# A change to a kernel

A Trainium2 kernel in Tile for eight cores. Each change is traced through the code before it is run; then its result is given, and at the end why.

## The inputs

From the reference program:

~~~python
D_MODEL = 1024
BATCH = 1
SEQ = 1024
DEPTH = 2
HEAD_DIM = 64
BLOCK = 128
WINDOW = 128
GRID_W = 64
A_HEADS = 6
A_KV_HEADS = 2
B_HEADS = 6
B_KV_HEADS = 2
C_HEADS = 6
C_V_DIM = 2 * HEAD_DIM
X_HEADS = 4
MEM_LEN = 256
REL_HEADS = 6
REL_BUCKETS = 32
REL_MAX_DIST = 128
ROPE_THETA = 10000.0
EPS = 1e-6
NEG_INF = -1e30
N_EVEN = (DEPTH + 1) // 2
N_ODD = DEPTH // 2
EVEN_MIX = (A_HEADS + B_HEADS + X_HEADS) * HEAD_DIM
ODD_MIX = C_HEADS * C_V_DIM + X_HEADS * HEAD_DIM
EVEN_SPLITS = (A_HEADS * HEAD_DIM, A_KV_HEADS * HEAD_DIM, A_KV_HEADS * HEAD_DIM,
               B_HEADS * HEAD_DIM, B_KV_HEADS * HEAD_DIM, B_KV_HEADS * HEAD_DIM,
               X_HEADS * HEAD_DIM, EVEN_MIX)
ODD_SPLITS = (C_HEADS * HEAD_DIM, C_HEADS * HEAD_DIM, C_HEADS * HEAD_DIM, C_HEADS * HEAD_DIM,
              C_HEADS * C_V_DIM, X_HEADS * HEAD_DIM, ODD_MIX)
EVEN_IN = sum(EVEN_SPLITS)
ODD_IN = sum(ODD_SPLITS)
kernel_name = "hybrid_window_axial_diff_encoder"
def setup_float32(seed: int = 0) -> dict:
    key = jax.random.key(0)
    ks = jax.random.split(key, 21)
    f32 = jnp.float32
    nrm = lambda k, shape, s: jax.random.normal(k, shape, f32) * s
    gain = lambda k, shape: 1.0 + 0.02 * jax.random.normal(k, shape, f32)
    dinv = D_MODEL ** -0.5
    return {
        "x": nrm(ks[0], (BATCH, SEQ, D_MODEL), 1.0),
        "mem": nrm(ks[1], (BATCH, MEM_LEN, D_MODEL), 1.0),
        "rel_bias": nrm(ks[2], (REL_BUCKETS, REL_HEADS), 0.5),
        "mem_norm": gain(ks[3], (D_MODEL,)),
        "final_norm": gain(ks[4], (D_MODEL,)),
        "even_norm": gain(ks[5], (N_EVEN, D_MODEL)),
        "even_w_in": nrm(ks[6], (N_EVEN, D_MODEL, EVEN_IN), dinv),
        "even_sink": nrm(ks[7], (N_EVEN, A_HEADS), 1.0),
        "even_q_norm": gain(ks[8], (N_EVEN, HEAD_DIM)),
        "even_k_norm": gain(ks[9], (N_EVEN, HEAD_DIM)),
        "even_w_mem_kv": nrm(ks[10], (N_EVEN, D_MODEL, 2 * X_HEADS * HEAD_DIM), dinv),
        "even_w_out": nrm(ks[11], (N_EVEN, EVEN_MIX, D_MODEL), EVEN_MIX ** -0.5),
        "odd_norm": gain(ks[12], (N_ODD, D_MODEL)),
        "odd_w_in": nrm(ks[13], (N_ODD, D_MODEL, ODD_IN), dinv),
        "odd_lambda_q1": nrm(ks[14], (N_ODD, HEAD_DIM), 0.1),
        "odd_lambda_k1": nrm(ks[15], (N_ODD, HEAD_DIM), 0.1),
        "odd_lambda_q2": nrm(ks[16], (N_ODD, HEAD_DIM), 0.1),
        "odd_lambda_k2": nrm(ks[17], (N_ODD, HEAD_DIM), 0.1),
        "odd_subln": gain(ks[18], (N_ODD, C_V_DIM)),
        "odd_w_mem_kv": nrm(ks[19], (N_ODD, D_MODEL, 2 * X_HEADS * HEAD_DIM), dinv),
        "odd_w_out": nrm(ks[20], (N_ODD, ODD_MIX, D_MODEL), ODD_MIX ** -0.5),
    }
def setup_float32(seed=0):
    import zlib
    import numpy as np
    out = dict(_drawn_inputs(seed))
    spreads = {}
    factors = {'mem_norm': 8.0,
     'final_norm': 23.778,
     'even_norm': 8.0,
     'even_sink': 8.0,
     'even_q_norm': 8.0,
     'even_k_norm': 8.0,
     'odd_norm': 4.071,
     'odd_lambda_q1': 200.0,
     'odd_subln': 200.0}
    for name, (base, spread) in spreads.items():
        noise = np.random.default_rng([zlib.crc32(name.encode()), seed]).standard_normal(out[name].shape)
        drawn = base * np.exp(spread * noise) if base else spread * noise
        out[name] = __import__('jax').numpy.asarray(drawn.astype(out[name].dtype))
    for name, factor in factors.items():
        out[name] = (out[name] * factor).astype(out[name].dtype)
    return out
def setup_inputs():
    return {k: jnp.asarray(v).astype(jnp.bfloat16) for k, v in setup_float32(0).items()}
~~~

## The kernel

This version passes the check below.

~~~python
import math
from contextlib import ExitStack
import ml_dtypes
import numpy as np
import concourse.bass as bass
from concourse import dve_ops, mybir
F32 = mybir.dt.float32
BF16 = mybir.dt.bfloat16
F16 = mybir.dt.float16
ALU = mybir.AluOpType
ACTF = mybir.ActivationFunctionType
AX = mybir.AxisListType
PSUM = bass.MemoryType.PSUM
DRAM = bass.MemoryType.DRAM
NEG = -1e30
EPS = 1e-6
GROUPS = [list(range(8))]
LAM_INIT = 0.8 - 0.6 * math.exp(-0.3)
LINE = 2560
WL = 1664
def input_shard_spec():
    c8 = ("core_a", "core_b", "hbm")
    return {
        "x": (None, c8, None),
        "even_w_mem_kv": (None, None, c8),
        "odd_w_mem_kv": (None, None, c8),
    }
def _bucket(rel):
    n = np.abs(rel)
    nf = np.maximum(n, 1).astype(np.float32)
    large = 8 + (
        np.log(nf / np.float32(8)) / np.float32(math.log(16.0)) * np.float32(8)
    ).astype(np.int32)
    large = np.minimum(large, 15)
    return np.where(rel > 0, 16, 0) + np.where(n < 8, n, large)
def _onehot():
    m = np.zeros((33, LINE), np.float32)
    for x in range(2048):
        m[int(_bucket(np.array(1023 - x))), x] = 1.0
    for x in range(2048, 2560):
        rel = 255 - (x - 2048)
        row = int(_bucket(np.array(rel))) if abs(rel) <= 128 else 32
        m[row, x] = 1.0
    return m.astype(ml_dtypes.bfloat16)
def _rope():
    inv = 1.0 / (10000.0 ** (np.arange(0, 32, 2, dtype=np.float32) / 32))
    t = np.arange(1024)
    ang = np.concatenate(
        [(t // 64).astype(np.float32)[:, None] * inv, (t % 64).astype(np.float32)[:, None] * inv], -1
    )
    c, s = np.cos(ang).reshape(1024, 2, 1, 16), np.sin(ang).reshape(1024, 2, 1, 16)
    c = np.repeat(c, 2, axis=2).reshape(1024, 64)
    s = np.repeat(s, 2, axis=2).reshape(1024, 64)
    return np.concatenate([c, s], -1).astype(np.float32)
def kernel(tc, ins, outs):
    nc = tc.nc
    ET = mybir.EngineType
    with tc.manual_schedule(engines={ET.PE, ET.Activation, ET.DVE, ET.Pool, ET.SP}):
        _body(tc, nc, ins, outs[0])
def _body(tc, nc, ins, out):
    V, S, T, G = nc.vector, nc.scalar, nc.tensor, nc.gpsimd
    P = 128
    oh_d = nc.inline_tensor(_onehot(), "onehot_c")
    rope_d = nc.inline_tensor(_rope(), "rope_c")
    id_d = nc.inline_tensor(np.eye(128, dtype=np.float16), "ident_h")
    idb_d = nc.inline_tensor(np.eye(128).astype(ml_dtypes.bfloat16), "ident_b")
    vt = np.zeros((8, 2), np.float32)
    vt[0, 0] = NEG
    vt[7, 1] = NEG
    vt_d = nc.inline_tensor(vt, "valid_c")
    with ExitStack() as es:
        cp = es.enter_context(tc.tile_pool(name="cp", bufs=1))
        wp = es.enter_context(tc.tile_pool(name="wp", bufs=2))
        ps_s = es.enter_context(tc.tile_pool(name="ps_s", bufs=2, space=PSUM))
        ps_t = es.enter_context(tc.tile_pool(name="ps_t", bufs=2, space=PSUM))
        ps_o = es.enter_context(tc.tile_pool(name="ps_o", bufs=2, space=PSUM))
        dp = es.enter_context(tc.tile_pool(name="dp", bufs=1, space=DRAM))
        def ctile(shape, dt, name, tag=None):
            return cp.tile(shape, dt, name=name, tag=tag or name)
        def s_tile(shape=(128, 1024)):
            return ps_s.tile(list(shape), F32, name="s", tag="s")
        def t_tile(shape, dt):
            return ps_t.tile(list(shape), dt, name="t", tag="t")
        def o_tile(n=512):
            return ps_o.tile([128, n], F32, name="o", tag="o")
        ld = nc.sync.dma_start
        ev = ctile([128, 10, 768], F16, "ev", "eva")
        evm = ctile([128, 8, 384], F16, "evm", "evb")
        xb = ctile([128, 1024], BF16, "xb")
        idb = ctile([128, 128], BF16, "idb")
        idh = ctile([128, 128], F16, "idh")
        gn = ctile([16, 128], BF16, "gn")
        rope = ctile([128, 2, 64], F32, "rope")
        gqk = ctile([128, 2, 64], BF16, "gqk")
        oh = ctile([33, WL], BF16, "oh", "m1")
        tab = ctile([33, 6], BF16, "tab")
        vtt = ctile([128, 2], F32, "vtt")
        sink = ctile([128, 6], BF16, "sink")
        w0kv = ctile([128, 8, 512], BF16, "w0kv", "t8")
        w0q = ctile([128, 8, 1024], BF16, "w0q", "wq")
        w0g = ctile([128, 8, 1024], BF16, "w0g", "wg")
        mb = ctile([128, 2, 1024], BF16, "mb", "m3")
        wm = ctile([128, 8, 128], BF16, "wm")
        w0d = ins["even_w_in"][0, :, :].rearrange("(k p) c -> p k c", p=128)
        w1d = ins["odd_w_in"][0, :, :].rearrange("(k p) c -> p k c", p=128)
        def ldw(dst, o, src, a, b, step):
            for k in range(0, 8, step):
                ld(out=dst[:, k:k + step, o:o + b - a], in_=src[:, k:k + step, a:b])
        def send(cc, sem, dst, src):
            inc = cc.remote_dma_broadcast_einops(dst, src, remote_sem=sem, repeat="R p f -> S p R f")
            cc.wait_inc(sem, inc, acquire=[dst])
        ld(out=xb[:], in_=ins["x"][0, :, :])
        V.memset(tab[:], NEG)
        warm = ctile([128, 512], F16, "warm", "q32")
        V.memset(warm[:], 0.0)
        S.dma_start(out=idb[:], in_=idb_d[:, :])
        S.dma_start(out=gn[0:8, :], in_=ins["even_norm"][0, :].rearrange("(k p) -> k p", p=128))
        S.dma_start(out=tab[0:32, :], in_=ins["rel_bias"][:, :])
        mhalf = ctile([128, 16], F32, "mhalf")
        G.memset(mhalf[:], -0.5)
        G.dma_start(out=gn[8:16, :], in_=ins["mem_norm"][:].rearrange("(k p) -> k p", p=128))
        G.dma_start(out=idh[:], in_=id_d[:, :])
        G.dma_start(out=gqk[:, 0, :], in_=ins["even_q_norm"][0:1, :].to_broadcast([128, 64]))
        G.dma_start(out=gqk[:, 1, :], in_=ins["even_k_norm"][0:1, :].to_broadcast([128, 64]))
        G.memset(ev[:, 0, 0:384], 0.0)
        G.memset(ev[:, 9, 0:384], 0.0)
        ones = ctile([128, 128], F16, "ones")
        G.memset(ones[:], 1.0)
        es0 = es.enter_context(ExitStack())
        cc0 = es0.enter_context(
            tc.collective(replica_groups=GROUPS, shared_outs=[ev[:, 1:9, :], evm[:]], sems=2)
        )
        ld(out=oh[:, 1152:WL], in_=oh_d[:, 2048:LINE])
        ldw(w0kv, 256, w0d, 1024, 1280, 4)
        pid_s = nc.sync.partition_id()
        ld(out=rope[:].rearrange("p a b -> p (a b)"), in_=rope_d[bass.ds(pid_s * 128, 128), :])
        ldw(w0kv, 0, w0d, 384, 640, 4)
        ldw(w0q, 0, w0d, 0, 384, 4)
        wps = o_tile()
        def warm_pe(n, new=False):
            w = o_tile() if new else wps
            for _ in range(n):
                T.matmul(w[:], ones[:] if new else warm[:, 0:128], wo0[:, 0, 0:512] if new else warm[:], start=True, stop=True)
        def pow_mhalf(dst, src, w):
            G.tensor_tensor(dst, src, mhalf[:, 0:w], op=ALU.pow)
        def rsqrt_mean(dst, ss, n, w):
            V.tensor_scalar(dst, ss, 1.0 / n, EPS, op0=ALU.mult, op1=ALU.add)
            pow_mhalf(dst, dst, w)
        def sumsq(src, dst):
            junk = wp.tile([128, 1024], F16, name="junk", tag="e", bufs=4)
            S.activation(junk[:], src, ACTF.Square, accum_out=dst)
        def copy_out(eng, dst, src):
            if eng is S:
                S.activation(dst, src, ACTF.Copy)
            else:
                eng.tensor_copy(dst, src)
        warm_pe(4)
        ssx = ctile([128, 4], F32, "ssx")
        rx = ctile([128, 4], F32, "rx")
        rx8 = ctile([128, 2], F32, "rx8")
        sumsq(xb[:], ssx[:, 0:1])
        gT = ctile([128, 16], F32, "gT")
        tp = t_tile([128, 8, 128], BF16)
        for k in range(8):
            T.transpose(tp[:, k, :], xb[:, k * 128:(k + 1) * 128], idb[:])
        gp = t_tile([128, 16], BF16)
        T.transpose(gp[:], gn[:], idb[0:16, 0:16])
        V.tensor_copy(gT[:], gp[:])
        hi0 = ctile([128, 8, 128], F16, "hi0", "n1")
        lo0 = ctile([128, 8, 128], F16, "lo0", "n2")
        xT = ctile([128, 8, 128], BF16, "xT", "yT")
        V.tensor_copy(xT[:], tp[:])
        V.tensor_scalar(rx[:, 0:1], ssx[:, 0:1], 1.0 / 1024, EPS, op0=ALU.mult, op1=ALU.add)
        pow_mhalf(rx[:, 0:1], rx[:, 0:1], 1)
        for k in range(8):
            if k % 3 == 2:
                G.tensor_scalar(hi0[:, k, :], xT[:, k, :], gT[:, k:k + 1], None, op0=ALU.mult)
            else:
                S.activation(hi0[:, k, :], xT[:, k, :], ACTF.Copy, scale=gT[:, k:k + 1])
        line_sb = ctile([6, WL], BF16, "line_sb", "m2")
        line_d = dp.tile([6, 1152], BF16, name="line_d")
        lineA_d = dp.tile([6, 512], BF16, name="lineA_d")
        def bias_line(a, b, n):
            lp = o_tile()
            T.matmul(lp[0:6, 0:b - a], tab[:], oh[:, a:b], start=True, stop=True)
            copy_out(V if n else S, line_sb[:, a:b], lp[0:6, 0:b - a])
            warm_pe(n)
        bias_line(1152, WL, 3)
        ld(out=lineA_d[:], in_=line_sb[:, 1152:WL])
        ldw(w0q, 384, w0d, 640, 1024, 4)
        ldw(w0q, 768, w0d, 1280, 1536, 4)
        biasA = ctile([128, 6, 384], BF16, "biasA", "m6")
        lA_ap = lineA_d[:]
        ld(out=biasA[:], in_=bass.AP(lA_ap.tensor, lA_ap.offset, [[1, 128], [512, 6], [1, 384]]))
        ld(out=vtt[:], in_=vt_d[bass.ds(pid_s, 1), :].to_broadcast([128, 2]))
        ld(out=sink[:], in_=ins["even_sink"][0:1, :].to_broadcast([128, 6]))
        for k in range(8):
            V.scalar_tensor_tensor(
                lo0[:, k, :], xT[:, k, :], gT[:, k:k + 1], hi0[:, k, :], op0=ALU.mult, op1=ALU.subtract
            )
        V.tensor_scalar(rx8[:, 0:1], rx[:, 0:1], 0.125, None, op0=ALU.mult)
        V.tensor_scalar(rx8[:, 1:2], rx[:, 0:1], 0.5, None, op0=ALU.mult)
        rt = ctile([128, 2, 2, 64], F32, "rt")
        for qk in (1, 0):
            for cs in range(2):
                V.scalar_tensor_tensor(
                    rt[:, qk, cs, :], rope[:, cs, :], 0.125 if qk == 0 else 1.0, gqk[:, qk, :],
                    op0=ALU.mult, op1=ALU.mult,
                )
        pay = ctile([128, 768], F16, "pay")
        paym = ctile([128, 384], F16, "paym")
        def proj_hi(ps, w, a, b, klo):
            for k in range(8):
                T.matmul(ps[:, 0:b - a], hi0[:, k, :], w[:, k, a:b], start=(k == 0), stop=(k == 7 and klo == 0))
        def proj_lo(ps, w, a, klo):
            for k in range(8):
                T.matmul(ps[:, 0:klo], lo0[:, k, :], w[:, k, a:a + klo], start=False, stop=(k == 7))
        def rope_combine(dst, t1, t2):
            d = dst.rearrange("p h (s t q) -> p (h s) t q", s=2, t=2)
            a = t1.rearrange("p h (s t q) -> p (h s) t q", s=2, t=2)
            b = t2.rearrange("p h (s t q) -> p (h s) t q", s=2, t=2)
            V.tensor_tensor(d[:, :, 0, :], a[:, :, 0, :], b[:, :, 1, :], op=ALU.subtract)
            V.tensor_tensor(d[:, :, 1, :], b[:, :, 0, :], a[:, :, 1, :], op=ALU.add)
        kb = s_tile((128, 512))
        ka = s_tile((128, 512))
        k32 = ctile([128, 2, 64], F32, "k32")
        bk32 = ctile([128, 2, 64], F32, "bk32")
        rk32 = ctile([128, 2, 64], F32, "rk32")
        ssk = ctile([128, 2], F32, "ssk")
        rsk = ctile([128, 2], F32, "rsk")
        kt = ctile([128, 2, 2, 64], F32, "kt")
        kst = ctile([128, 4, 2, 64], F16, "kst")
        proj_hi(kb, w0kv, 256, 512, 128)
        proj_lo(kb, w0kv, 256, 128)
        S.activation(bk32[:], kb[:, 0:128], ACTF.Copy, scale=rx[:, 0:1])
        ksq = wp.tile([128, 1024], F32, name="ksq", tag="big", bufs=2)
        for h in range(2):
            S.activation(ksq[:, h * 64:h * 64 + 64], bk32[:, h, :], ACTF.Square, accum_out=ssk[:, h:h + 1])
        S.activation(pay[:, 640:768], kb[:, 128:256], ACTF.Copy, scale=rx[:, 0:1])
        proj_hi(ka, w0kv, 0, 256, 128)
        proj_lo(ka, w0kv, 0, 128)
        for cs in range(2):
            V.tensor_tensor(
                kt[:, cs, :, :], bk32[:], rt[:, 1, cs:cs + 1, :].to_broadcast([128, 2, 64]), op=ALU.mult
            )
        rope_combine(rk32[:], kt[:, 0, :, :], kt[:, 1, :, :])
        rsqrt_mean(rsk[:], ssk[:], 64, 2)
        S.activation(k32[:], ka[:, 0:128], ACTF.Copy, scale=rx[:, 0:1])
        S.activation(pay[:, 256:384], ka[:, 128:256], ACTF.Copy, scale=rx[:, 0:1])
        for h in range(2):
            V.tensor_scalar(kst[:, 2 + h, 0, :], rk32[:, h, :], rsk[:, h:h + 1], None, op0=ALU.mult)
            V.scalar_tensor_tensor(
                kst[:, 2 + h, 1, :], rk32[:, h, :], rsk[:, h:h + 1], kst[:, 2 + h, 0, :],
                op0=ALU.mult, op1=ALU.subtract,
            )
        V.tensor_copy(kst[:, 0:2, 0, :], k32[:])
        V.tensor_tensor(kst[:, 0:2, 1, :], k32[:], kst[:, 0:2, 0, :], op=ALU.subtract)
        def k_T(a, dst):
            tk = t_tile([128, 2, 128], F16)
            for i in range(2):
                T.transpose(tk[:, i, :], kst[:, a + i, :, :].rearrange("p a b -> p (a b)"), idh[:])
            V.tensor_copy(dst, tk[:].rearrange("p a b -> p (a b)"))
        qa = s_tile((128, 512))
        proj_hi(qa, w0q, 0, 384, 384)
        k_T(2, pay[:, 384:640])
        k_T(0, pay[:, 0:256])
        send(cc0, cc0.sems[0], ev[:, 1:9, :], pay[:])
        V.tensor_copy(mb[0:1, 0, 0:8], pay[0:1, 0:8])
        for t in range(2):
            ld(out=mb[:, t, :], in_=ins["mem"][0, t * 128:(t + 1) * 128, :])
        ld(out=oh[:, 0:1152], in_=oh_d[:, bass.ds(pid_s * 128, 1152)])
        ldw(w0g, 0, w0d, 1536, 2560, 1)
        ld(out=wm[:, :, 0:64], in_=ins["even_w_mem_kv"][0, :, :].rearrange("(k p) c -> p k c", p=128))
        ld(out=wm[:, :, 64:128], in_=ins["odd_w_mem_kv"][0, :, :].rearrange("(k p) c -> p k c", p=128))
        wo0 = ctile([128, 8, 1024], BF16, "wo0", "wo")
        wo0d = ins["even_w_out"][0, :, :].rearrange("(k p) c -> p k c", p=128)
        ldw(wo0, 0, wo0d, 0, 1024, 1)
        w1kv = ctile([128, 8, 1536], BF16, "w1kv", "w1kv")
        ldw(w1kv, 0, w1d, 768, 1536, 2)
        ldw(w1kv, 768, w1d, 1536, 2304, 2)
        g1 = ctile([128, 1024], BF16, "g1", "gx")
        ld(out=g1[:], in_=ins["odd_norm"][0:1, :].to_broadcast([128, 1024]))
        lv = ctile([128, 4, 64], BF16, "lv")
        for i, n in enumerate(("odd_lambda_q1", "odd_lambda_k1", "odd_lambda_q2", "odd_lambda_k2")):
            ld(out=lv[:, i, :], in_=ins[n][0:1, :].to_broadcast([128, 64]))
        sub = ctile([128, 128], BF16, "sub")
        ld(out=sub[:], in_=ins["odd_subln"][0:1, :].to_broadcast([128, 128]))
        w1q = ctile([128, 8, 1024], BF16, "w1q", "wq")
        ldw(w1q, 0, w1d, 0, 768, 2)
        ldw(w1q, 768, w1d, 2304, 2560, 4)
        w1g = ctile([128, 8, 1024], BF16, "w1g", "wg")
        ldw(w1g, 0, w1d, 2560, 3584, 1)
        proj_lo(qa, w0q, 0, 384)
        q32 = ctile([128, 6, 64], F32, "q32", "q32")
        bq32 = ctile([128, 6, 64], F32, "bq32")
        S.activation(q32[:], qa[:, 0:384], ACTF.Copy, scale=rx8[:, 0:1])
        qb = s_tile((128, 512))
        proj_hi(qb, w0q, 384, 768, 384)
        proj_lo(qb, w0q, 384, 384)
        S.activation(bq32[:], qb[:, 0:384], ACTF.Copy, scale=rx[:, 0:1])
        qT = ctile([128, 16, 2, 128], F16, "qT", "t8")
        def q_split(src, nh):
            qs = wp.tile([128, 6, 2, 2, 64], F16, name="qs", tag="qs", bufs=2)
            V.tensor_copy(qs[:, 0:nh, 0, 0, :], src)
            V.tensor_tensor(qs[:, 0:nh, 1, 0, :], src, qs[:, 0:nh, 0, 0, :], op=ALU.subtract)
            G.tensor_copy(qs[:, 0:nh, 0, 1, :], qs[:, 0:nh, 0, 0, :])
            G.tensor_copy(qs[:, 0:nh, 1, 1, :], qs[:, 0:nh, 1, 0, :])
            return qs
        def q_T(qs, a, n, h0, eng):
            tq = t_tile([128, n, 2, 128], F16)
            for j in range(n):
                for hl in range(2):
                    T.transpose(tq[:, j, hl, :], qs[:, a + j, hl, :, :].rearrange("p a b -> p (a b)"), idh[:])
            copy_out(eng, qT[:, h0:h0 + n, :, :], tq[:])
        pid_v = nc.vector.partition_id()
        qsA = q_split(q32[:], 6)
        V.tensor_scalar(biasA[:, :, 256:384], biasA[:, :, 256:384], vtt[:, 0:1], None, op0=ALU.add)
        V.tensor_scalar(biasA[:, :, 0:128], biasA[:, :, 0:128], vtt[:, 1:2], None, op0=ALU.add)
        xp = s_tile((128, 512))
        proj_hi(xp, w0q, 768, 1024, 256)
        proj_lo(xp, w0q, 768, 256)
        xq32 = ctile([128, 4, 64], F32, "xq32")
        S.activation(xq32[:], xp[:, 0:256], ACTF.Copy, scale=rx8[:, 0:1])
        ssq = ctile([128, 6], F32, "ssq")
        rsq = ctile([128, 6], F32, "rsq")
        sqj = ctile([128, 6, 64], F32, "sqj")
        V.tensor_tensor(sqj[:], bq32[:], bq32[:], op=ALU.mult)
        V.tensor_reduce(ssq[:], sqj[:], axis=AX.X, op=ALU.add)
        rsqrt_mean(rsq[:], ssq[:], 64, 6)
        t1 = ctile([128, 6, 64], F32, "t1", "sqj")
        t2 = ctile([128, 6, 64], F32, "t2", "t2")
        V.tensor_tensor(t1[:], bq32[:], rt[:, 0, 0:1, :].to_broadcast([128, 6, 64]), op=ALU.mult)
        V.tensor_tensor(t2[:], bq32[:], rt[:, 0, 1:2, :].to_broadcast([128, 6, 64]), op=ALU.mult)
        bqr = ctile([128, 6, 64], F32, "bqr", "q32")
        rope_combine(bqr[:], t1[:], t2[:])
        q_T(qsA, 0, 3, 0, S)
        q_T(qsA, 3, 3, 3, S)
        mT = ctile([128, 8, 256], BF16, "mT", "m4")
        tms = [None, None]
        def mem_T(kk):
            tms[kk] = t_tile([128, 4, 256], BF16)
            for k in range(4):
                for t in range(2):
                    c = (kk * 4 + k) * 128
                    T.transpose(tms[kk][:, k, t * 128:(t + 1) * 128], mb[:, t, c:c + 128], idb[:])
        def mem_copy(kk):
            S.activation(mT[:, kk * 4:kk * 4 + 4, :], tms[kk][:], ACTF.Copy)
        nsink = ctile([128, 6], F32, "nsink")
        V.tensor_scalar(nsink[:], sink[:], -1.0, None, op0=ALU.mult)
        y0 = ctile([128, 1024], F16, "y0", "n3")
        def exp_rows(dst, src, nm, l, scale=1.0):
            S.activation(dst, src, ACTF.Exp, bias=nm, scale=scale, accum_out=l)
        def e_tile():
            return wp.tile([128, 1024], F16, name="e", tag="e", bufs=4)
        def et_tile():
            return wp.tile([128, 8, 128], F16, name="et", tag="et", bufs=3)
        def probs_T(e, nt, eng):
            tt = t_tile([128, 8, 128], F16)
            for t in range(nt):
                T.transpose(tt[:, t, :], e[:, t * 128:(t + 1) * 128], idh[:])
            et = et_tile()
            copy_out(eng, et[:, 0:nt, :], tt[:, 0:nt, :])
            return et
        def run_units(units, lag_t, lag_pv, after=()):
            n = len(units)
            st = [None] * n
            after = dict(after)
            for i in range(n + lag_pv):
                if i < n:
                    st[i] = units[i][0]()
                if 0 <= i - lag_t < n:
                    j = i - lag_t
                    st[j] = units[j][1](st[j])
                if 0 <= i - lag_pv < n:
                    j = i - lag_pv
                    units[j][2](st[j])
                if i in after:
                    after[i]()
        def nothing(st=None):
            return st
        def scale_gate(yt, o, r, sg, yc, nh):
            n = nh * 64
            tmp = wp.tile([128, 6, 64], F32, name="ftmp", tag="ftmp", bufs=1)
            V.tensor_tensor(
                tmp[:, 0:nh, :], o[:, 0:n].rearrange("p (h c) -> p h c", h=nh),
                r.unsqueeze(2).to_broadcast([128, nh, 64]), op=ALU.mult,
            )
            G.tensor_tensor(
                yt[:, yc:yc + n], tmp[:, 0:nh, :].rearrange("p h c -> p (h c)"), sg[:, yc:yc + n], op=ALU.mult
            )
        def gate_unit(hT, wf, rhalf, sg):
            def s():
                gps = s_tile()
                for j in range(2):
                    for k in range(8):
                        T.matmul(
                            gps[:, j * 512:(j + 1) * 512], hT[:, k, :], wf()[:, k, j * 512:j * 512 + 512],
                            start=(k == 0), stop=(k == 7),
                        )
                th = wp.tile([128, 1024], F32, name="th", tag="big", bufs=2)
                S.activation(th[:], gps[:], ACTF.Tanh, scale=rhalf)
                zr = wp.tile([128, 1024], F32, name="zr", tag="big", bufs=2)
                S.activation(zr[:], gps[:], ACTF.Copy, scale=rhalf)
                return th, zr
            def stt(x):
                V.scalar_tensor_tensor(sg[:], x[0][:], 1.0, x[1][:], op0=ALU.add, op1=ALU.mult)
            return s, stt
        def cross_unit(qTf, mkTf, mvf, sg, yt, k=None):
            lx = wp.tile([128, 4], F32, name="xl", tag="xl")
            def s():
                xs = s_tile((128, 4, 256))
                for h in range(4):
                    terms = qTf(h)
                    for i, lh in enumerate(terms):
                        T.matmul(xs[:, h, :], lh, mkTf(h), start=(i == 0), stop=(i == len(terms) - 1))
                mx = wp.tile([128, 4], F32, name="xmx", tag="xmx")
                V.tensor_reduce(mx[:], xs[:], axis=AX.X, op=ALU.max, negate=True)
                return xs, mx
            def ex(x):
                xs, mx = x
                e = e_tile()
                for h in range(4):
                    exp_rows(e[:, h * 256:(h + 1) * 256], xs[:, h, :], mx[:, h:h + 1], lx[:, h:h + 1])
                return e
            def t(e):
                return probs_T(e, 8, S)
            def pv(et):
                o = o_tile()
                for h in range(4):
                    for t in range(2):
                        T.matmul(
                            o[:, h * 64:h * 64 + 64], et[:, h * 2 + t, :], mvf(h, t), start=(t == 0), stop=(t == 1)
                        )
                V.reciprocal(lx[:], lx[:])
                if k is not None:
                    V.tensor_scalar(lx[:], lx[:], k, None, op0=ALU.mult)
                scale_gate(yt, o, lx[:], sg, 768, 4)
            return s, ex, t, pv
        win = ctile([128, 3, 384], F16, "win", "m5")
        sg0 = ctile([128, 1024], F32, "sg0", "m4")
        nmA = ctile([128, 6], F32, "nmA")
        lA = ctile([128, 6], F32, "lA")
        seA = ctile([128, 6], F32, "seA")
        oA = [None]
        def a_unit(hp):
            a = hp * 2
            def s():
                sp = s_tile((128, 2, 512))
                for j in range(2):
                    h = a + j
                    kv = h // 3
                    for hl in range(2):
                        T.matmul(
                            sp[:, j, 0:384], qT[:, h, hl, :], win[:, :, kv * 128:(kv + 1) * 128],
                            start=(hl == 0), stop=(hl == 1),
                        )
                sa = wp.tile([128, 2, 384], F32, name="sa", tag="big", bufs=2)
                for j in range(2):
                    h = a + j
                    V.tensor_tensor_reduce(
                        sa[:, j, :], sp[:, j, 0:384], biasA[:, h, ::-1], -1.0, 3e38, ALU.add, ALU.min, nmA[:, h:h + 1]
                    )
                V.tensor_tensor(nmA[:, a:a + 2], nmA[:, a:a + 2], nsink[:, a:a + 2], op=ALU.min)
                return sa
            def ex(sa):
                e = e_tile()
                for j in range(2):
                    h = a + j
                    exp_rows(e[:, j * 384:(j + 1) * 384], sa[:, j, :], nmA[:, h:h + 1], lA[:, h:h + 1], scale=-1.0)
                return e
            def t(e):
                return probs_T(e, 6, V)
            def pv(et):
                if hp == 0:
                    oA[0] = o_tile()
                o = oA[0]
                for j in range(2):
                    h = a + j
                    kv = h // 3
                    for t in range(3):
                        T.matmul(
                            o[:, h * 64:h * 64 + 64], et[:, j * 3 + t, :], win[:, t, 256 + kv * 64:320 + kv * 64],
                            start=(t == 0), stop=(t == 2),
                        )
            return s, ex, t, pv
        nmB = ctile([128, 6], F32, "nmB")
        lB = ctile([128, 6], F32, "lB")
        oB = [None] * 3
        def b_unit(h):
            kv = h // 3
            def s():
                sp = s_tile()
                for j in range(2):
                    for hl in range(2):
                        T.matmul(
                            sp[:, j * 512:(j + 1) * 512], qT[:, 6 + h, hl, :],
                            ev[:, 1 + 4 * j:5 + 4 * j, 384 + kv * 128:512 + kv * 128],
                            start=(hl == 0), stop=(hl == 1),
                        )
                V.tensor_reduce(nmB[:, h:h + 1], sp[:], axis=AX.X, op=ALU.max, negate=True)
                return sp
            def ex(sp):
                e = e_tile()
                exp_rows(e[:], sp[:], nmB[:, h:h + 1], lB[:, h:h + 1])
                return e
            def t(e):
                return probs_T(e, 8, S if h in (1, 3) else V)
            def pv(et):
                p = h // 2
                if h % 2 == 0:
                    oB[p] = o_tile()
                o = oB[p]
                for t in range(8):
                    T.matmul(
                        o[:, (h % 2) * 64:(h % 2) * 64 + 64], et[:, t, :], ev[:, 1 + t, 640 + kv * 64:704 + kv * 64],
                        start=(t == 0), stop=(t == 7),
                    )
                if h % 2:
                    V.reciprocal(lB[:, h - 1:h + 1], lB[:, h - 1:h + 1])
                    if p < 2:
                        scale_gate(y0, o, lB[:, h - 1:h + 1], sg0, 384 + p * 128, 2)
                    else:
                        for q in range(2):
                            c = 640 + q * 64
                            V.scalar_tensor_tensor(
                                y0[:, c:c + 64], o[:, q * 64:q * 64 + 64], lB[:, 4 + q:5 + q], sg0[:, c:c + 64],
                                op0=ALU.mult, op1=ALU.mult,
                            )
            return s, ex, t, pv
        qT1 = ctile([128, 16, 128], F16, "qT1", "m6")
        mkT0 = ctile([128, 4, 256], F16, "mkT0", "wm")
        mkT1 = ctile([128, 2, 256], F16, "mkT1", "kt")
        mk1n = ctile([128, 2, 4, 64], F16, "mk1n", "kst")
        mv1 = ctile([128, 4, 128], F16, "mv1", "xq32")
        def mem_keys():
            G.tensor_copy(
                mk1n[:].rearrange("p t h c -> p h t c"),
                evm[:, 0:4, 256:384].rearrange("p h (t c) -> p h t c", t=2),
            )
            G.tensor_copy(mv1[:], evm[:, 4:8, 256:384])
            G.memset(qT1[:], 0.0)
            tmk = t_tile([128, 4, 256], F16)
            for h in range(4):
                for t in range(2):
                    T.transpose(tmk[:, h, t * 128:(t + 1) * 128], evm[:, h, t * 128:t * 128 + 128], idh[:])
            V.tensor_copy(mkT0[:], tmk[:])
        def mem_keys1():
            tmk1 = t_tile([128, 2, 256], F16)
            for pr in range(2):
                for t in range(2):
                    T.transpose(
                        tmk1[:, pr, t * 128:(t + 1) * 128],
                        mk1n[:, t, 2 * pr:2 * pr + 2, :].rearrange("p a b -> p (a b)"), idh[:],
                    )
            S.activation(mkT1[:], tmk1[:], ACTF.Copy)
        ys = [y0, None]
        yT0 = ctile([128, 8, 128], F16, "yT0", "yT")
        yTs = [yT0, None]
        def chunk_T(i, a, b, eng):
            dt, ident = (F16, idh) if i == 0 else (BF16, idb)
            ty = t_tile([128, b - a, 128], dt)
            for k in range(a, b):
                T.transpose(ty[:, k - a, :], ys[i][:, k * 128:(k + 1) * 128], ident[:])
            copy_out(eng, yTs[i][:, a:b, :], ty[:])
        pps = [None, None]
        def out_mm(i, wo, ks, js=(0, 1), start=False, stop=False):
            for j in js:
                if start:
                    pps[j] = s_tile((128, 512))
                for k in ks:
                    T.matmul(
                        pps[j][:], yTs[i][:, k, :], wo[:, k, j * 512:(j + 1) * 512],
                        start=(start and k == ks[0]), stop=(stop and k == ks[-1]),
                    )
        xu0 = cross_unit(
            lambda h: [qT[:, 12 + h, 0, :], qT[:, 12 + h, 1, :]],
            lambda h: mkT0[:, h, :],
            lambda h, t: evm[:, 4 + h, t * 128:t * 128 + 64],
            sg0, y0,
        )
        au = [a_unit(h) for h in range(3)]
        V.tensor_copy(win[:], ev[:, bass.ds(pid_v, 3), 0:384])
        ea0 = au[0][0]()
        mem_T(0)
        mem_copy(0)
        ea0 = au[0][1](ea0)
        V.tensor_tensor(bqr[:], bqr[:], rsq[:].unsqueeze(2).to_broadcast([128, 6, 64]), op=ALU.mult)
        qsB = q_split(bqr[:], 6)
        mem_T(1)
        mem_copy(1)
        ea1 = au[1][0]()
        ea1 = au[1][1](ea1)
        for t in range(2):
            sumsq(mb[:, t, :], ssx[:, 1 + t:2 + t])
        ta0 = au[0][2](ea0)
        q_T(qsB, 0, 3, 6, V)
        q_T(qsB, 3, 3, 9, V)
        ea2 = au[2][0]()
        ea2 = au[2][1](ea2)
        V.tensor_tensor(seA[:], nmA[:], nsink[:], op=ALU.subtract)
        S.activation(seA[:], seA[:], ACTF.Exp)
        rsqrt_mean(rx[:, 1:3], ssx[:, 1:3], 1024, 2)
        bias_line(0, 512, 0)
        bias_line(512, 1024, 0)
        ta1 = au[1][2](ea1)
        qsX = q_split(xq32[:], 4)
        hm = ctile([128, 2, 8, 256], F16, "hm", "t12")
        for k in range(8):
            S.activation(hm[:, 0, k, :], mT[:, k, :], ACTF.Copy, scale=gT[:, 8 + k:9 + k])
            V.scalar_tensor_tensor(
                hm[:, 1, k, :], mT[:, k, :], gT[:, 8 + k:9 + k], hm[:, 0, k, :], op0=ALU.mult, op1=ALU.subtract
            )
        V.tensor_tensor(lA[:], lA[:], seA[:], op=ALU.add)
        V.reciprocal(lA[:], lA[:])
        gu = gate_unit(hi0, lambda: w0g, rx8[:, 1:2], sg0)
        gs = gu[0]()
        bias_line(1024, 1152, 0)
        ld(out=line_d[:], in_=line_sb[:, 0:1152])
        biasN = ctile([128, 6, 1024], BF16, "biasN", "t12")
        la = line_d[:]
        for h in range(6):
            ld(
                out=biasN[:, h, :],
                in_=bass.AP(la.tensor, la.offset + h * 1152, [[1, 128], [1, 1024]]),
            )
        au[0][3](ta0)
        au[1][3](ta1)
        bu = [b_unit(h) for h in range(6)]
        st = [None] * 7
        st[0] = bu[0][0]()
        st[0] = bu[0][1](st[0])
        gu[1](gs)
        ta2 = au[2][2](ea2)
        q_T(qsX, 0, 4, 12, V)
        m32 = ctile([128, 2, 128], F32, "m32", "n3")
        mp = o_tile(256)
        for t in range(2):
            for hl in range(2):
                for k in range(8):
                    T.matmul(
                        mp[:, t * 128:(t + 1) * 128], hm[:, hl, k, t * 128:(t + 1) * 128], wm[:, k, :],
                        start=(hl == 0 and k == 0), stop=(hl == 1 and k == 7),
                    )
        for t in range(2):
            S.activation(m32[:, t, :], mp[:, t * 128:(t + 1) * 128], ACTF.Copy, scale=rx[:, 1 + t:2 + t])
        st[1] = bu[1][0]()
        au[2][3](ta2)
        scale_gate(y0, oA[0], lA[:], sg0, 0, 6)
        pm0 = paym[:, 0:256].rearrange("p (t a c) -> p t a c", t=2, a=2)
        V.tensor_copy(pm0[:, :, 0, :], m32[:, :, 0:64])
        V.tensor_tensor(pm0[:, :, 1, :], m32[:, :, 0:64], pm0[:, :, 0, :], op=ALU.subtract)
        V.tensor_copy(paym[:, 256:384].rearrange("p (t c) -> p t c", t=2), m32[:, :, 64:128])
        send(cc0, cc0.sems[1], evm[:], paym[:])
        es0.close()
        lprod = ctile([128, 2, 64], F32, "lprod")
        lsum = ctile([128, 2], F32, "lsum")
        lexp = ctile([128, 2], F32, "lexp")
        lam = ctile([128, 4], F32, "lam")
        lmi = ctile([128, 1], mybir.dt.int32, "lmi")
        diag1 = ctile([128, 128], F16, "diag1")
        gsub = ctile([128, 128], F32, "gsub")
        def lam_a():
            for i in range(2):
                V.tensor_tensor(lprod[:, i, :], lv[:, 2 * i, :], lv[:, 2 * i + 1, :], op=ALU.mult)
            V.tensor_reduce(lsum[:], lprod[:], axis=AX.X, op=ALU.add)
            S.activation(lexp[:], lsum[:], ACTF.Exp)
        def lam_b():
            V.scalar_tensor_tensor(lam[:, 0:1], lexp[:, 0:1], LAM_INIT, lexp[:, 1:2], op0=ALU.add, op1=ALU.subtract)
            V.scalar_tensor_tensor(lam[:, 1:2], lam[:, 0:1], -1.0, lam[:, 0:1], op0=ALU.mult, op1=ALU.max)
            V.tensor_scalar(lam[:, 1:2], lam[:, 1:2], 1.0, None, op0=ALU.max)
            V.tensor_scalar(
                lmi[:], lam[:, 1:2].bitcast(mybir.dt.int32), 0x7F800000, None, op0=ALU.bitwise_and
            )
            V.reciprocal(lam[:, 1:2], lmi[:].bitcast(F32))
            V.scalar_tensor_tensor(lam[:, 2:3], lam[:, 0:1], -1.0, lam[:, 1:2], op0=ALU.mult, op1=ALU.mult)
            V.scalar_tensor_tensor(lam[:, 3:4], lam[:, 1:2], EPS, lam[:, 1:2], op0=ALU.mult, op1=ALU.mult)
            V.tensor_scalar(diag1[:], idh[:], lam[:, 1:2], None, op0=ALU.mult)
            V.tensor_scalar(gsub[:], sub[:], 1.0 - LAM_INIT, None, op0=ALU.mult)
        un = [bu[0], bu[1], bu[2], bu[3], bu[4], xu0, bu[5]]
        def sm(i):
            st[i] = un[i][0]()
        def ex(i):
            st[i] = un[i][1](st[i])
        def tr(i):
            st[i] = un[i][2](st[i])
        def pv(i):
            un[i][3](st[i])
        ex(1)
        sm(2)
        tr(0)
        ex(2)
        sm(3)
        tr(1)
        pv(0)
        ex(3)
        sm(4)
        tr(2)
        chunk_T(0, 0, 3, V)
        pv(1)
        ex(4)
        mem_keys()
        sm(5)
        tr(3)
        pv(2)
        ex(5)
        sm(6)
        tr(4)
        pv(3)
        chunk_T(0, 3, 4, S)
        ex(6)
        tr(5)
        pv(4)
        pv(5)
        chunk_T(0, 4, 5, S)
        tr(6)
        out_mm(0, wo0, [0, 1, 2, 3, 4], start=True)
        pv(6)
        chunk_T(0, 6, 8, S)
        out_mm(0, wo0, [6, 7])
        chunk_T(0, 5, 6, V)
        out_mm(0, wo0, [5], stop=True)
        mem_keys1()
        warm_pe(6, True)
        pay1k = ctile([128, 768], F16, "pay1k", "pay")
        pay1v = ctile([128, 768], F16, "pay1v", "m2")
        ev1k = ctile([128, 8, 768], F16, "ev1k", "eva")
        ev1v = ctile([128, 8, 768], F16, "ev1v", "evb")
        es1 = es.enter_context(ExitStack())
        cc1 = es1.enter_context(tc.collective(replica_groups=GROUPS, shared_outs=[ev1k[:], ev1v[:]], sems=2))
        x1 = ctile([128, 1024], F32, "x1", "m3")
        h1 = ctile([128, 1024], F16, "h1", "n2")
        hT1 = ctile([128, 8, 128], F16, "hT1", "n1")
        ss1 = ctile([128, 4], F32, "ss1")
        r1 = ctile([128, 4], F32, "r1")
        rd = ctile([128, 2, 128], F16, "rd")
        rbc = ctile([128, 128], F32, "rbc")
        def half(t, j):
            return t[:, j * 512:(j + 1) * 512]
        def add_sq(xout, xin, i, j):
            V.tensor_tensor(half(xout, j), pps[j][:], half(xin, j), op=ALU.add)
            junk = wp.tile([128, 1024], F16, name="junk", tag="e", bufs=4)
            S.activation(junk[:, 0:512], half(xout, j), ACTF.Square, accum_out=ss1[:, 2 * i + j:2 * i + j + 1])
        def x_rsqrt(i):
            V.tensor_tensor(ss1[:, 2 * i:2 * i + 1], ss1[:, 2 * i:2 * i + 1], ss1[:, 2 * i + 1:2 * i + 2], op=ALU.add)
            rsqrt_mean(r1[:, 2 * i:2 * i + 1], ss1[:, 2 * i:2 * i + 1], 1024, 1)
        add_sq(x1, xb, 0, 0)
        G.tensor_tensor(half(h1, 0), half(x1, 0), half(g1, 0), op=ALU.mult)
        add_sq(x1, xb, 0, 1)
        V.tensor_tensor(half(h1, 1), half(x1, 1), half(g1, 1), op=ALU.mult)
        for j in range(2):
            th1 = t_tile([128, 4, 128], F16)
            for k in range(4):
                T.transpose(th1[:, k, :], h1[:, (4 * j + k) * 128:(4 * j + k + 1) * 128], idh[:])
            copy_out(S if j else V, hT1[:, 4 * j:4 * j + 4, :], th1[:])
        x_rsqrt(0)
        V.tensor_scalar(r1[:, 1:2], r1[:, 0:1], 0.5, None, op0=ALU.mult)
        V.tensor_scalar(rd[:, 0, :], idh[:], r1[:, 0:1], None, op0=ALU.mult)
        V.scalar_tensor_tensor(rd[:, 1, :], idh[:], r1[:, 0:1], rd[:, 0, :], op0=ALU.mult, op1=ALU.subtract)
        def proj1_T(ps, w, o, blocks):
            for i in blocks:
                for k in range(8):
                    T.matmul(
                        ps[:, i * 128:(i + 1) * 128], w[:, k, o + i * 128:o + (i + 1) * 128], hT1[:, k, :],
                        start=(k == 0), stop=(k == 7),
                    )
        kp = [s_tile((128, 512)) for _ in range(2)]
        proj1_T(kp[0], w1kv, 0, range(3))
        rps = t_tile([128, 128], F32)
        for i in range(2):
            T.matmul(rps[:], ones[:], rd[:, i, :], start=(i == 0), stop=(i == 1))
        S.activation(rbc[:], rps[:], ACTF.Copy)
        lam_a()
        proj1_T(kp[1], w1kv, 384, range(3))
        for j in range(2):
            V.tensor_tensor(
                pay1k[:, j * 384:(j + 1) * 384].rearrange("p (a b) -> p a b", a=3),
                kp[j][:, 0:384].rearrange("p (a b) -> p a b", a=3),
                rbc[:].unsqueeze(1).to_broadcast([128, 3, 128]), op=ALU.mult,
            )
        send(cc1, cc1.sems[0], ev1k[:], pay1k[:])
        lam_b()
        for j in range(2):
            vp = s_tile((128, 512))
            for k in range(8):
                T.matmul(
                    vp[:, 0:384], hT1[:, k, :], w1kv[:, k, 768 + j * 384:768 + (j + 1) * 384],
                    start=(k == 0), stop=(k == 7),
                )
            S.activation(pay1v[:, j * 384:(j + 1) * 384], vp[:, 0:384], ACTF.Copy, scale=r1[:, 0:1])
        send(cc1, cc1.sems[1], ev1v[:], pay1v[:])
        es1.close()
        evo = ctile([128, 8, 1024], BF16, "evo", "w1kv")
        es2 = es.enter_context(ExitStack())
        cc2 = es2.enter_context(tc.collective(replica_groups=GROUPS, shared_outs=[evo[:]], sems=1))
        gf = ctile([128, 1024], BF16, "gf", "gx")
        ld(out=gf[:], in_=ins["final_norm"][:].unsqueeze(0).to_broadcast([128, 1024]))
        wo1 = ctile([128, 8, 1024], BF16, "wo1", "wo")
        S.activation(wo1[0:1, 0, 0:8], pay1v[0:1, 384:392], ACTF.Copy)
        wo1d = ins["odd_w_out"][0, :, :].rearrange("(k p) c -> p k c", p=128)
        ldw(wo1, 0, wo1d, 0, 1024, 1)
        qd = qT1[:].rearrange("p (a b) q -> p a b q", b=2)
        for j in range(2):
            qp = s_tile((128, 512))
            proj1_T(qp, w1q, j * 512, range(4))
            for b in range(2):
                p0 = b * 64
                V.scalar_tensor_tensor(
                    qd[p0:p0 + 64, 4 * j:4 * j + 4, b, :],
                    qp[p0:p0 + 64, :].rearrange("p (a q) -> p a q", a=4), 0.125,
                    rbc[p0:p0 + 64, :].unsqueeze(1).to_broadcast([64, 4, 128]), op0=ALU.mult, op1=ALU.mult,
                )
        sg1 = ctile([128, 1024], F32, "sg1", "m5")
        y1 = ctile([128, 1024], BF16, "y1", "n3")
        yT1 = ctile([128, 8, 128], BF16, "yT1", "yT")
        ys[1], yTs[1] = y1, yT1
        th1 = ctile([128, 1024], F32, "th1", "m4")
        def gate_half(j):
            gps = o_tile()
            for k in range(8):
                T.matmul(gps[:], hT1[:, k, :], w1g[:, k, j * 512:(j + 1) * 512], start=(k == 0), stop=(k == 7))
            S.activation(half(th1, j), gps[:], ACTF.Tanh, scale=r1[:, 1:2])
            return gps
        def gate_stt(j, gps):
            V.scalar_tensor_tensor(half(sg1, j), half(th1, j), 1.0, gps[:], op0=ALU.add, op1=ALU.mult)
            a, n = (0, 4) if j == 0 else (512, 2)
            s3 = sg1[:, a:a + n * 128].rearrange("p (h e) -> p h e", h=n)
            G.tensor_tensor(s3, s3, gsub[:].unsqueeze(1).to_broadcast([128, n, 128]), op=ALU.mult)
        xu1 = cross_unit(
            lambda h: [qT1[:, 12 + h, :]],
            lambda h: mkT1[:, h // 2, :],
            lambda h, t: mv1[:, h, t * 64:t * 64 + 64],
            sg1, y1, r1[:, 1:2],
        )
        nmC = ctile([128, 12], F32, "nmC")
        lC = ctile([128, 12], F32, "lC")
        cC = ctile([128, 6], F32, "cC")
        elC = ctile([128, 6], F32, "elC")
        ssC = ctile([128, 6], F32, "ssC")
        rvC = ctile([128, 6], F32, "rvC")
        oC = [None] * 6
        def c_unit(h):
            def s(i):
                j12 = i * 6 + h
                sp = s_tile()
                for j in range(2):
                    T.matmul(
                        sp[:, j * 512:(j + 1) * 512], qT1[:, j12, :],
                        ev1k[:, 4 * j:4 * j + 4, (j12 // 2) * 128:(j12 // 2 + 1) * 128],
                        start=True, stop=True,
                    )
                sb = wp.tile([128, 1024], F32, name="sb", tag="big", bufs=2)
                V.tensor_tensor_reduce(
                    sb[:], sp[:], biasN[:, h, ::-1], -1.0, 3e38, ALU.add, ALU.min, nmC[:, j12:j12 + 1]
                )
                return e_tile(), sb, j12
            def ex(x):
                e, sb, j12 = x
                exp_rows(e[:], sb[:], nmC[:, j12:j12 + 1], lC[:, j12:j12 + 1], scale=-1.0)
            def diag(es_):
                l1, l2 = lC[:, h:h + 1], lC[:, 6 + h:7 + h]
                E = V if h == 5 else G
                V.reciprocal(cC[:, h:h + 1], l2)
                E.tensor_tensor(cC[:, h:h + 1], cC[:, h:h + 1], l1, op=ALU.mult)
                d2 = wp.tile([128, 128], F16, name="d2", tag="d2")
                E.tensor_scalar(d2[:], idh[:], cC[:, h:h + 1], lam[:, 2:3], op0=ALU.mult, op1=ALU.mult)
                G.tensor_tensor(elC[:, h:h + 1], l1, l1, op=ALU.mult)
                G.tensor_scalar(elC[:, h:h + 1], elC[:, h:h + 1], lam[:, 3:4], None, op0=ALU.mult)
                return d2
            def t_half(es_, d2, et, half):
                tt = t_tile([128, 4, 128], F32)
                for t in range(4):
                    c = (half * 4 + t) * 128
                    T.matmul(tt[:, t, :], es_[0][0][:, c:c + 128], diag1[:], start=True, stop=False)
                    T.matmul(tt[:, t, :], es_[1][0][:, c:c + 128], d2[:], start=False, stop=True)
                copy_out(S if half == 0 else V, et[:, half * 4:half * 4 + 4, :], tt[:])
            def pv(et):
                oC[h] = o_tile(128)
                o = oC[h][:]
                for t in range(8):
                    T.matmul(
                        o, et[:, t, :], ev1v[:, t, h * 128:(h + 1) * 128], start=(t == 0), stop=(t == 7)
                    )
                sqj1 = wp.tile([128, 128], F32, name="sqj1", tag="sqj1")
                S.activation(sqj1[:], o, ACTF.Square, accum_out=ssC[:, h:h + 1])
            def fin():
                rv = rvC[:, h:h + 1]
                G.tensor_scalar(rv, ssC[:, h:h + 1], 1.0 / 128, elC[:, h:h + 1], op0=ALU.mult, op1=ALU.add)
                pow_mhalf(rv, rv, 1)
                G.tensor_tensor(rv, rv, r1[:, 1:2], op=ALU.mult)
            def fin_y():
                c = h * 128
                V.scalar_tensor_tensor(
                    y1[:, c:c + 128], oC[h][:], rvC[:, h:h + 1], sg1[:, c:c + 128],
                    op0=ALU.mult, op1=ALU.mult,
                )
            return s, ex, diag, t_half, pv, fin, fin_y
        cu = [c_unit(h) for h in range(6)]
        es_ = [None] * 6
        d2s = [None] * 6
        ets = [None] * 6
        def c_step(h):
            a, b, c = h < 6, 0 <= h - 2 < 6, 0 <= h - 3 < 6
            if a:
                es_[h] = [cu[h][0](0)]
            if a:
                cu[h][1](es_[h][0])
            if 0 <= h - 1 < 6:
                d2s[h - 1] = cu[h - 1][2](es_[h - 1])
            if a:
                es_[h].append(cu[h][0](1))
            if b:
                ets[h - 2] = et_tile()
                cu[h - 2][3](es_[h - 2], d2s[h - 2], ets[h - 2], 0)
            if a:
                cu[h][1](es_[h][1])
            if b:
                cu[h - 2][3](es_[h - 2], d2s[h - 2], ets[h - 2], 1)
            if 0 <= h - 4 < 5:
                cu[h - 4][6]()
            if c:
                cu[h - 3][4](ets[h - 3])
                cu[h - 3][5]()
        c_step(0)
        g0 = gate_half(0)
        xe = xu1[1](xu1[0]())
        c_step(1)
        gate_stt(0, g0)
        xt = xu1[2](xe)
        g1_ = gate_half(1)
        c_step(2)
        gate_stt(1, g1_)
        xu1[3](xt)
        c_step(3)
        c_step(4)
        c_step(5)
        c_step(6)
        chunk_T(1, 6, 8, V)
        c_step(7)
        out_mm(1, wo1, [6, 7], start=True)
        c_step(8)
        chunk_T(1, 0, 4, S)
        out_mm(1, wo1, [0, 1, 2, 3])
        chunk_T(1, 4, 5, S)
        out_mm(1, wo1, [4])
        cu[5][6]()
        chunk_T(1, 5, 6, V)
        out_mm(1, wo1, [5], stop=True)
        x2 = ctile([128, 1024], F32, "x2", "m4")
        fo = ctile([128, 1024], BF16, "fo", "n1")
        xg = ctile([128, 1024], F32, "xg", "m3")
        add_sq(x2, x1, 1, 0)
        G.tensor_tensor(half(xg, 0), half(x2, 0), half(gf, 0), op=ALU.mult)
        add_sq(x2, x1, 1, 1)
        x_rsqrt(1)
        V.tensor_tensor(half(xg, 1), half(x2, 1), half(gf, 1), op=ALU.mult)
        S.activation(half(fo, 0), half(xg, 0), ACTF.Copy, scale=r1[:, 2:3])
        V.tensor_scalar(half(fo, 1), half(xg, 1), r1[:, 2:3], None, op0=ALU.mult)
        send(cc2, cc2.sems[0], evo[:], fo[:])
        es2.close()
        nc.sync.dma_start(out=out[0, :, :].rearrange("(r p) f -> p r f", p=128), in_=evo[:])
~~~

## The check

Each version is built for the chip and then run in the instruction-level simulator with its race detector on. The run must end, and the outputs must be finite and agree with the reference within bounds. A version can fail by a data race, a semaphore race, a deadlock, NaN or inf, wrong values, a read of memory that it has not written, or a refusal by the build. The simulator fills memory that was never written with NaN and refuses most reads of bytes that still belong to an earlier tile. Tile gives a tile its slot at its first write; tiles of one tag take their slots in the order in which the code first writes them, while other ready work may be reordered; a deadlock over slots is found when the kernel is built.

## Change 1, to the kernel above

~~~diff
--- before.py
+++ after.py
@@ -3,7 +3,8 @@
 import ml_dtypes
 import numpy as np
 import concourse.bass as bass
-from concourse import dve_ops, mybir
+from concourse import mybir
+from concourse.libnrt import PhysicalAddress, get_dma_mask_from_physical, logical_to_physical_core_id
 F32 = mybir.dt.float32
 BF16 = mybir.dt.bfloat16
 F16 = mybir.dt.float16
@@ -955,6 +956,17 @@
         V.tensor_tensor(half(xg, 1), half(x2, 1), half(gf, 1), op=ALU.mult)
         S.activation(half(fo, 0), half(xg, 0), ACTF.Copy, scale=r1[:, 2:3])
         V.tensor_scalar(half(fo, 1), half(xg, 1), r1[:, 2:3], None, op0=ALU.mult)
-        send(cc2, cc2.sems[0], evo[:], fo[:])
+        for arm in tc.SwitchCoreId([mybir.EngineType.Pool], n=128):
+            rank = arm.logical % 8
+            chip = [
+                PhysicalAddress.from_phys(logical_to_physical_core_id(arm.logical - rank + q, 0)) for q in range(8)
+            ]
+            masks = [get_dma_mask_from_physical(p.phys, chip[0].phys) for p in chip]
+            cc2.remote_dma(
+                evo[:, rank, :], fo[:], remote_sem=cc2.sems[0],
+                pid=chip[0].pnc, routing_id=chip[0].rid, dma_engine_mask=masks[rank],
+            )
+            if rank == 0:
+                cc2.wait_inc(cc2.sems[0], sum(m.bit_count() for m in masks), acquire=[evo[:]])
         es2.close()
         nc.sync.dma_start(out=out[0, :, :].rearrange("(r p) f -> p r f", p=128), in_=evo[:])
~~~

### Trace

1. The hunks in order.
   - Import: `dve_ops` is dropped; `PhysicalAddress`, `get_dma_mask_from_physical` and `logical_to_physical_core_id` come in.
   - Tail: `send(cc2, ...)` is replaced by a 128-arm switch on Pool. Each arm issues one `cc2.remote_dma` from `fo` [128, 1024] BF16 into slice `evo[:, rank, :]` of the core at `chip[0]`, on `cc2.sems[0]`. A `wait_inc` with `acquire=[evo[:]]` stands only in arms with `rank == 0`. `es2.close()` and the store of all of `evo` to `out` stay unchanged. The tags involved are "w1kv" (`evo`) and "n1" (`fo`).

2. Does the lost import break a name? The body uses `V.tensor_tensor_reduce`, `ALU`, `ACTF` and `AX`. All come from `nc` or `mybir`, and no printed line says `dve_ops.`. Whether importing that module has a side effect is not printed. The name check closes.

3. Arms and ranks. For logical 0: `rank` is 0 and `chip` covers cores 0 to 7. For logical 3: `rank` is 3, the base is 3 - 3 = 0, and `chip[0]` is core 0. For logical 7: `rank` is 7 with base 0. For logical 127: `rank` is 7 and the base is 120. With `GROUPS = [list(range(8))]`, arms 0 to 7 are the ones that matter if the logical ids start at 0. In all eight, the destination core is `chip[0]`.

4. Shapes of the remote copy. `evo` is [128, 8, 1024] BF16, so `evo[:, rank, :]` is [128, 1024] at free offset rank * 2048 bytes. `fo` is [128, 1024] BF16, 2048 bytes per partition. The shapes and dtypes match, so there is no cast. Both sides step partitions in dim 0, which suits the rule that the partition comes from dim 0 alone. The eight slices, 0 to 2047 up to 14336 to 16383 bytes, are disjoint, so two senders never write the same byte on core 0.

5. Is `fo` complete before Pool sends it? `half(fo, 0)` is written by ScalarE and `half(fo, 1)` by VectorE, both traced before the switch. The remote copy reads `fo[:]`, so each arm depends on both writers, and Tile emits those semaphores. `fo` takes tag "n1" after `hT1`, whose last readers, the gate and query matmuls, come much earlier. No later tile takes "n1", so nothing overwrites the source while the copy is in flight.

6. Is core 0's `evo` free when a peer writes? `evo` takes the "w1kv" slot: 8 * 1536 * 2 = 24576 bytes for `w1kv`, against 16384 for `evo`. The last readers of `w1kv` are the value projections before `es1.close()`. `tc.collective(... shared_outs=[evo[:]])` is still entered at the same place, and the new copies still go through `cc2`. The lines of the ready handshake are not printed; the copy remains inside the collective that names `evo` as shared.

7. Semaphore count on core 0. Each sender uses `masks[rank]`, and core 0 waits for the sum of `m.bit_count()` over all eight masks. The Trainium skill's DMA page says that each participating engine posts a +1 when its data has landed, and that only the full count means that all of it landed. If a masked copy posts one increment per selected engine, the wait is met only after all eight copies. No other increment of `cc2.sems[0]` is printed, and a single wait reads it. A count below the sum cannot be another wait's target. How `remote_dma` turns the mask into increments is not printed, so a mismatch cannot be shown.

8. Does core 0 store complete data? Its wait acquires `evo[:]`, and the SP store reads `evo[:]` afterwards. The acquire supplies the Pool-to-SP dependency, so the store on core 0 sees eight landed slices. Core 0's result should be right.

9. What do cores 1 to 7 store? Take core 3. Its arm has `rank` 3: it sends `fo` to core 0 and skips the `if rank == 0` block. No peer addresses core 3, since all eight arms name `chip[0].pnc` and `chip[0].rid`. The rest of core 3's program then runs `nc.sync.dma_start(out=out[0, :, :]..., in_=evo[:])`, which is outside the switch and has no condition on the rank.

10. Who writes core 3's `evo` before that store? Besides the `acquire` in the rank-0 arm, the printed uses of `evo` are the `ctile` call, the `shared_outs` list, the remote destination and the store. The first two write no data, and the third writes core 0's memory. In the old code the broadcast in `send` filled all eight slices on every core. That writer is now gone for seven cores, along with the wait that covered the store there.

11. What do those bytes hold? The slot last held `w1kv`, so core 3's 16384 bytes per partition are either bytes of the earlier tile or, if the slot is treated as new, bytes never written for `evo`. Both forms are refused by the stated check: NaN in unwritten memory, or a read of bytes that belong to an earlier tile. Nothing printed confines the run to core 0, and the kernel is one for eight cores.

12. Could this pass because only core 0's `out` is compared? That would excuse wrong values on the other cores, and the change looks built on that idea. It would not by itself excuse the read in step 9. Whether the simulator applies the refusal to a core whose output is ignored, or whether a collective's shared output counts as written, is not shown; this is the main reason for doubt.

13. Remaining places. The arms carry only Pool work, and GpSimd touches SBUF there, never PSUM. The preceding Pool instruction is the `xg` multiply, which reads `x2` and `gf` and does not touch `fo`. With no wait on cores 1 to 7, their SP store may run early, but it touches only local `evo` and local `out`; no peer writes there, so no race arises.

14. Weighing. Steps 5 to 8 leave core 0 sound, subject to the unprinted mask accounting. Steps 9 to 11 give a read that happens on seven cores under every schedule, with no writer. The forecast is a refused read of `evo` outside core 0; the alternative is a pass if only core 0 is judged.

Verdict before the run: it reads memory that it has not written, or goes out of bounds (chance of passing: 42 in 100).

### Result

The version read memory that it had not written, or went out of bounds.

~~~text
concourse.bass_interp.WorkerFailure: Worker process crashed during simulation: 2 (exit code 1), 3 (exit code 1), 6 (exit code 1)
Worker 2 raised RuntimeError: Attempt to read data for sbuf tensor evo_1141 (id: 139) accessed memory that's potentially conflicting with
- w1kv_334 (line 80, id: 48)
(The other workers' errors are in this exception's `raised`, and on stderr.)
~~~

## Trying a fix

Steps 9 to 11 found this: workers 2, 3 and 6 are nonzero ranks, and the refused tile `evo_1141` lies on bytes still belonging to `w1kv_334`. The final store must be confined to rank 0, after its announced count; the rank-0 arm provides both.

~~~diff
--- before.py
+++ after.py
@@ -969,4 +969,4 @@
             if rank == 0:
                 cc2.wait_inc(cc2.sems[0], sum(m.bit_count() for m in masks), acquire=[evo[:]])
+                G.dma_start(out=out[0, :, :].rearrange("(r p) f -> p r f", p=128), in_=evo[:])
         es2.close()
-        nc.sync.dma_start(out=out[0, :, :].rearrange("(r p) f -> p r f", p=128), in_=evo[:])
~~~

Only rank 0 now reads `evo`, and that read in its arm waits for the arm's announced count. Pool issues core 0's own send before the store, so that wait does not hold back its share. The slot use is unchanged. The remaining risks are the mask-derived count, which the first failure may have hidden, a local Pool DMA inside an arm, and a check that needs `out` on ranks 1 to 7. The expected result is a pass. Chance of passing: 72 in 100.

The patched version passed the check.

The run confirms that the moved store passes, that the mask-derived sum is met, and that the check needs no `out` from ranks 1 to 7; the patched version was not run on a chip. The patch cures the fault: no read of `evo` is left on those ranks, and the gather to rank 0 stays. It gives up the issue of the store from SP, which moves to Pool, and any write of `out` on ranks 1 to 7. The printed code shows no other read of `evo` to mend.

## Why change 1 failed

The deciding rule is the check's stated refusal of a read of bytes that still belong to an earlier tile. Before the change, the `send` broadcast protected the unconditional store: it filled all eight slices of `evo` on every core, and its acquire made the store wait for them.

On a chip (not run) the seven cores would store old weight bytes to their own `out`. The patched version stores nothing there, so whether that harms depends on whether those outputs are used, which is not printed.

The trace in hindsight. The forecast was right. Steps 9 to 11 decided it, and their byte counts recount correctly. Three side steps are wrong, and none carries the verdict. Step 13, like the end of step 10, says that the store on the seven cores has no wait. A read after the join waits for the largest count that any arm announced, and the join pads the other arms up to it. So the store waits there too, but the padding brings no data. Step 13 also calls the `xg` multiply the preceding Pool instruction. `x_rsqrt(1)` stands after it and reaches `pow_mhalf`, a Pool instruction on `r1`, which does not touch `fo` either. Step 8 speaks of a Pool-to-SP dependency, but `wait_inc` by default executes nothing on Pool; the store, as a later read of `evo`, waits for the count itself. Step 11 left two forms open; the message settles on the earlier tile's bytes. Step 12's doubt is settled in two parts: a read on the other cores is refused, while the patched version, which writes no `out` there, passes. Step 7's mask accounting rested on unprinted lines; the patched version keeps the same copies and sum and passes. Step 3 assumed that logical ids start at 0.

To carry over. When a broadcast to all cores is replaced by a gather to one core, check every later read of the gathered buffer on every core. A core that no longer receives the data must either skip the read or have the bytes written some other way first; otherwise it reads bytes that nobody wrote for that tile.
